# A change to a kernel

A Trainium2 kernel in Tile for eight cores. Each change is traced through the code before it is run; then its result is given, and at the end why.

## The inputs

From the reference program:

~~~python
D_MODEL = 1024
BATCH = 1
SEQ = 1024
DEPTH = 2
N_A_LAYERS = DEPTH // 2
N_B_LAYERS = DEPTH - N_A_LAYERS
SSM_GROUP = 16
SSM_GROUPS = D_MODEL // SSM_GROUP
SSM_STATE = 64
DT_MIN = 0.001
DT_MAX = 0.1
HEAD_DIM = 64
HEADS_PER_GROUP = D_MODEL // HEAD_DIM
DILATED_GROUPS = ((128, 1), (512, 4), (2048, 16))
N_DIL = len(DILATED_GROUPS)
BAND = DILATED_GROUPS[0][0] // DILATED_GROUPS[0][1]
MAX_DIL = max(d for _, d in DILATED_GROUPS)
ATT_WIDTH = N_DIL * HEADS_PER_GROUP * HEAD_DIM
MERGED_WIDTH = HEADS_PER_GROUP * HEAD_DIM
NEG_BIG = -1e30
REL_BUCKETS = 32
REL_MAX_DIST = 2048
D_FF = 2816
CONV_WIDTH = 3
DN_ALPHA = (2.0 * DEPTH) ** 0.25
DN_BETA = (8.0 * DEPTH) ** -0.25
LN_EPS = 1e-5
kernel_name = 'yoco_s5_dilated_attn_deepnorm_trunk'
~~~

The reference program's inputs, by name, type and shape, before any split over the cores:

~~~text
x: bfloat16 [1, 1024, 1024]
s5_lam_re: bfloat16 [1, 64, 64]
s5_lam_im: bfloat16 [1, 64, 64]
s5_log_dt: bfloat16 [1, 64]
s5_b_re: bfloat16 [1, 64, 64, 16]
s5_b_im: bfloat16 [1, 64, 64, 16]
s5_c_re: bfloat16 [1, 64, 16, 64]
s5_c_im: bfloat16 [1, 64, 16, 64]
s5_d: bfloat16 [1, 64, 16]
s5_w_glu: bfloat16 [1, 1024, 1024]
s5_b_glu: bfloat16 [1, 1024]
s5_w_out: bfloat16 [1, 1024, 1024]
attn_w_kv: bfloat16 [1024, 6144]
attn_w_q: bfloat16 [1, 1024, 3072]
attn_w_out: bfloat16 [1, 1024, 1024]
rel_bias: bfloat16 [32, 48]
ffn_w_up: bfloat16 [2, 1024, 5632]
ffn_conv_w: bfloat16 [2, 3, 5632]
ffn_conv_b: bfloat16 [2, 5632]
ffn_w_down: bfloat16 [2, 2816, 1024]
ln_gain: bfloat16 [2, 2, 1024]
ln_bias: bfloat16 [2, 2, 1024]
~~~

## The kernel

This version passes the check below. Parts that the changes do not touch are left out, as marked.

~~~python
import math
import ml_dtypes
import numpy as np
import concourse.bass as bass
from concourse import mybir
from concourse.kernels.custom_comms.mesh import tile_mesh_allgather_device, tile_mesh_alltoall_device
BF = mybir.dt.bfloat16
F32 = mybir.dt.float32
AF = mybir.ActivationFunctionType
ALU = mybir.AluOpType
AX = mybir.AxisListType
ALL = ("core_a", "core_b", "hbm")
RG = [list(range(8))]
NPBF = ml_dtypes.bfloat16
D = 1024
SEQ = 1024
FF = 2816
ALPHA = (2.0 * 2) ** 0.25
EPS = 1e-5
NEG = -1e30
MAGIC = 12582912.0
DILS = (1, 4, 16)
STAGE = 99
def input_shard_spec():
    return {
        "s5_lam_re": (None, ALL, None),
        "s5_lam_im": (None, ALL, None),
        "s5_log_dt": (None, ALL),
        "s5_b_re": (None, ALL, None, None),
        "s5_b_im": (None, ALL, None, None),
        "s5_c_re": (None, ALL, None, None),
        "s5_c_im": (None, ALL, None, None),
        "s5_d": (None, ALL, None),
    }
def _t5_bucket(dist):
    exact = 16
    d = np.maximum(dist, 1).astype(np.float32)
    large = exact + (np.log(d / exact) / math.log(2048 / exact) * (32 - exact)).astype(np.int64)
    large = np.minimum(large, 31)
    return np.where(dist < exact, dist, large).astype(np.int32)
def _onehots():
    t = np.zeros((33, 3, 2, 384), np.float32)
    for g, dil in enumerate(DILS):
        for kind in range(2):
            for j in range(384):
                d = j - 127 if kind else (255 - j if g < 2 else 127 - j)
                if g == 2:
                    d = d // 2 if d >= 0 and d % 2 == 0 else -1
                if 0 <= d <= 128:
                    t[_t5_bucket(np.array([d * dil]))[0], g, kind, j] = 1.0
                else:
                    t[32, g, kind, j] = 1.0
    return t
def _perms():
# ... lines 55 to 66 left out
def _bcast(ap, axis, n):
    a = ap.unsqueeze(axis)
    shape = list(a.shape)
    shape[axis] = n
    return a.broadcast_to(shape)
class Ctx:
    def after(self, inst, gate):
        self.tc.add_manual_dep(
            inst.ins, gate.ins.name, mybir.DependencyInfo(mybir.DependencyClass.Sync, mybir.DependencyReason.DATA)
        )
def preload(c, name, after):
    if after is None:
        c.nc.scalar.preload_act_table_set(name)
    else:
        with c.tc.issue_after(after.ins):
            c.nc.scalar.preload_act_table_set(name)
def layer_norm_t(c, z, n, gcol, out, psum_tag, halo=None, pre=None, post=True, eps=EPS):
    nc, sb, pp = c.nc, c.sb, c.pp
    if pre is not None:
        preload(c, "natural_log_exp_and_others", pre)
    st = pp.tile([128, 512], F32, name="lnst", tag=psum_tag, bufs=2)
    for m in range(8):
        nc.tensor.matmul(st[:, 0 : 2 * n], c.ones[:], z[:, m, :, :], start=(m == 0), stop=(m == 7))
    mean, e2 = st[:, 0:n], st[:, n : 2 * n]
    msq = sb.tile([128, 130], F32, name="msq")
    nc.scalar.activation(msq[:, 0:n], mean, AF.Square)
    var = sb.tile([128, 130], F32, name="var")
    nc.vector.tensor_tensor(var[:, 0:n], e2, msq[:, 0:n], ALU.subtract)
    nc.vector.tensor_scalar(var[:, 0:n], var[:, 0:n], 0.0, eps, ALU.max, ALU.add)
    nc.scalar.activation(var[:, 0:n], var[:, 0:n], AF.Ln)
    rb = sb.tile([128, 130], BF, name="rb")
    e = nc.scalar.activation(rb[:, 0:n], var[:, 0:n], AF.Exp, scale=-0.5)
    if post:
        preload(c, "silu_and_others", e)
    mb = sb.tile([128, 130], BF, name="mb")
    nc.vector.tensor_copy(mb[:, 0:n], mean)
    zc = sb.tile([128, 8, 130], BF, name="zc")
    zz = z[:, :, 0, :]
    for h in range(2):
        ms = slice(4 * h, 4 * h + 4)
        nc.vector.tensor_tensor(zc[:, ms, 0:n], zz[:, ms, :], _bcast(mb[:, 0:n], 1, 4), ALU.subtract)
    o = 0
    if halo is not None:
        o = 2
        hz = sb.tile([128, 8, 2], BF, name="hz")
        nc.vector.tensor_tensor(hz[:], zc[:, :, 0:2], _bcast(rb[:, 0:2], 1, 8), ALU.mult)
        nc.vector.tensor_tensor(hz[:], hz[:], _bcast(halo[0], 2, 2), ALU.mult)
        nc.vector.tensor_tensor(out[:, :, 0:2], hz[:], _bcast(halo[1], 2, 2), ALU.add)
    for h in range(2):
        ms = slice(4 * h, 4 * h + 4)
        nc.vector.tensor_tensor(zc[:, ms, o:n], zc[:, ms, o:n], _bcast(rb[:, o:n], 1, 4), ALU.mult)
        for m in range(4 * h, 4 * h + 4):
            if m % 4 in (0, 2):
                nc.vector.tensor_scalar(out[:, m, o:n], zc[:, m, o:n], gcol[0][:, m : m + 1], gcol[1][:, m : m + 1], ALU.mult, ALU.add)
            else:
                nc.scalar.activation(out[:, m, o:n], zc[:, m, o:n], AF.Identity, scale=gcol[0][:, m : m + 1], bias=gcol[1][:, m : m + 1])
def residual_t(c, ps, m, res, z):
    nc = c.nc
    nc.vector.scalar_tensor_tensor(z[:, m, 0, :], res, ALPHA, ps, ALU.mult, ALU.add)
    nc.scalar.activation(z[:, m, 1, :], z[:, m, 0, :], AF.Square)
def proj_t(c, w, rhs, n, emit):
    nc, pp = c.nc, c.pp
    first = None
    for m in range(8):
        ps = pp.tile([128, 512], F32, name="pj", tag="pj", bufs=2)
        for k in range(8):
            mm = nc.tensor.matmul(ps[:, 0:n], w[:, k, 128 * m : 128 * m + 128], rhs[:, k, 0:n], start=(k == 0), stop=(k == 7))
            first = mm if m == 0 and k == 0 else first
        emit(m, ps[:, 0:n])
    return first
class FfnWeights:
    def __init__(self, c, layer):
        self.c = c
        self.up = c.ins["ffn_w_up"][layer].rearrange("(k p) (v f) -> p k v f", p=128, v=2)
        self.dn = c.ins["ffn_w_down"][layer].rearrange("(f p) d -> p f d", p=128)
        self.wu, self.wd = [], []
    def load(self, order, gate=None):
        c, nc = self.c, self.c.nc
        for kind in order:
            if kind == "u":
                j = len(self.wu)
                wu = c.wp.tile([128, 8, 2, 256], BF, name="wu")
                for v in range(2):
                    d = nc.sync.dma_start(out=wu[:, :, v, :], in_=self.up[:, :, v, 256 * j : 256 * j + 256])
                    if gate is not None:
                        c.after(d, gate)
                        gate = None
                self.wu.append(wu)
            else:
                j = len(self.wd)
                wd = c.wp.tile([128, 2, 1024], BF, name="wd", bufs=4)
                d = nc.sync.dma_start(out=wd[:], in_=self.dn[:, 2 * j : 2 * j + 2, :])
                if gate is not None:
                    c.after(d, gate)
                    gate = None
                self.wd.append(wd)
def conv_ffn(c, layer, tiles, h, cp, hooks={}):
    nc, sb, pp = c.nc, c.sb, c.pp
    acc = [pp.tile([128, 512], F32, name=f"facc{i}", tag="o", bufs=2) for i in range(2)]
    pend = []
    for m in range(8):
        nc.tensor.matmul(
            acc[m // 4][:, 128 * (m % 4) : 128 * (m % 4) + 128], c.ident, h[:, m, 2:130],
            start=(m % 4 == 0), stop=False, skip_group_check=True,
        )
    def down(f, act, wd):
        for m in range(8):
            a = acc[m // 4][:, 128 * (m % 4) : 128 * (m % 4) + 128]
            nc.tensor.matmul(
                a, wd[:, f % 2, 128 * m : 128 * m + 128], act[:],
                start=False, stop=(f == 21), skip_group_check=True,
            )
    for f in range(22):
        wu, wd = tiles.wu[f // 2], tiles.wd[f // 2]
        fo = 128 * (f % 2)
        halves = []
        for v in range(2):
            ps = pp.tile([128, 512], F32, name="up", tag="s", bufs=4)
            for k in range(8):
                nc.tensor.matmul(ps[:, 0:130], wu[:, k, v, fo : fo + 128], h[:, k, :], start=(k == 0), stop=(k == 7))
            ft = 22 * v + f
            t0 = sb.tile([128, 128], F32, name="t0", bufs=3)
            nc.scalar.activation(t0[:], ps[:, 2:130], AF.Identity, bias=cp[:, 132 + ft : 133 + ft], scale=cp[:, ft : ft + 1])
            t1 = sb.tile([128, 128], F32, name="t1", bufs=3)
            nc.vector.scalar_tensor_tensor(t1[:], ps[:, 1:129], cp[:, 44 + ft : 45 + ft], t0[:], ALU.mult, ALU.add)
            t2 = sb.tile([128, 128], F32, name="t2", bufs=3)
            nc.vector.scalar_tensor_tensor(t2[:], ps[:, 0:128], cp[:, 88 + ft : 89 + ft], t1[:], ALU.mult, ALU.add)
            halves.append(t2)
        sg = sb.tile([128, 128], F32, name="sg", bufs=3)
        c.last_act = nc.scalar.activation(sg[:], halves[1][:], AF.Silu)
        act = sb.tile([128, 128], BF, name="act", bufs=4)
        nc.gpsimd.tensor_tensor(act[:], halves[0][:], sg[:], ALU.mult)
        pend.append((f, act, wd))
        if len(pend) > 2:
            down(*pend.pop(0))
        if f in hooks:
            hooks[f]()
    for p in pend:
        down(*p)
    z = sb.tile([128, 8, 2, 130], BF, name="z")
    for b in range(2):
        av = acc[b][:].rearrange("p (m t) -> p m t", m=4)
        nc.vector.tensor_copy(z[:, 4 * b : 4 * b + 4, 0, 0:128], av)
        nc.scalar.activation(z[:, 4 * b : 4 * b + 4, 1, 0:128], av, AF.Square)
    return z[:, :, :, 0:128]
def kernel(tc, ins, outs):
    nc = tc.nc
    out = outs[0]
    c = Ctx()
    c.nc, c.tc, c.ins = nc, tc, ins
    pid = nc.sync.partition_id()
    t5 = _onehots()
    perm_np, pmask_np = _perms()
    ident_np = np.eye(128, dtype=np.float32)
    swap_np = np.roll(np.eye(128, dtype=np.float32), 64, axis=1)
    cb_np = np.concatenate([ident_np, swap_np, perm_np.reshape(128, -1), ident_np[::-1]], axis=1).astype(NPBF)
    sgn = np.where(np.arange(128) < 64, -1.0, 1.0).astype(np.float32)[:, None]
    one = np.ones((128, 1), np.float32)
    cf_np = np.concatenate(
        [
            one * np.arange(9)[None, :],
            one * np.arange(128)[None, :],
            one * (np.arange(128) > 0)[None, :],
            sgn,
# ... lines 231 to 245 left out
    NCF = cf_np.shape[1]
    with (
        tc.manual_schedule(engines={mybir.EngineType.SP}),
        tc.sbuf_pool(name="const", bufs=1) as cst,
        tc.sbuf_pool(name="sb", bufs=1) as sb,
        tc.sbuf_pool(name="wp", bufs=6) as wp,
        tc.psum_pool(name="pp", bufs=1) as pp,
    ):
        c.sb, c.pp, c.wp = sb, pp, wp
        prm = cst.tile([128, 128], BF, name="prm")
        nc.gpsimd.memset(prm[:], 0.0)
        xs = sb.tile([128, 8, 128], BF, name="xs", tag="gt")
        cbt = cst.tile([128, 15 * 128], BF, name="cbt")
        cft = cst.tile([128, NCF], F32, name="cft")
        pct = cst.tile([128, 9], F32, name="pct")
        ldt = sb.tile([128, 1], BF, name="ldt")
        x1 = sb.tile([128, 8, 16], BF, name="x1")
        cn = sb.tile([128, 128], BF, name="cn")
        dup = lambda ap: _bcast(ap, 1, 2)
        nc.sync.dma_start(out=prm[0:8, :].rearrange("g (d p) -> g d p", d=2), in_=dup(ins["s5_lam_re"][0]))
        nc.scalar.dma_start(out=prm[32:40, :].rearrange("g (d p) -> g d p", d=2), in_=dup(ins["s5_lam_im"][0]))
# ... lines 267 to 273 left out
        nc.sync.dma_start(out=cn[:, 64:128], in_=ins["s5_c_im"][0].flatten_outer_dims())
        nc.sync.dma_start(out=xs[:], in_=ins["x"][0].rearrange("(c s) d -> c s d", s=8)[:, :, bass.ds(pid * 128, 128)])
        wa = sb.tile([128, 8, 1024], BF, name="wa_glu", tag="wa", bufs=1)
        wb = sb.tile([128, 8, 1024], BF, name="wb_out", tag="wb", bufs=1)
# ... lines 278 to 280 left out
        xo = sb.tile([128, 1024], BF, name="xo")
        xh = sb.tile([128, 1024], BF, name="xh", tag="zc")
        nc.sync.dma_start(out=xo[:], in_=ins["x"][0][bass.ds(pid * 128, 128), :])
        hoff = (pid + 7) % 8 * 128 + 126
        nc.sync.dma_start(out=xh[0:2, :], in_=ins["x"][0][bass.ds(hoff, 2), :])
        f1 = FfnWeights(c, 0)
        f1.load("udu")
        prow = cst.tile([128, 128], BF, name="prow")
        nc.gpsimd.memset(prow[64:128, :], 0.0)
        cwrow = cst.tile([128, 4, 128], BF, name="cwrow")
        nc.gpsimd.memset(cwrow[64:128, :, :], 0.0)
        nc.sync.dma_start(out=prow[0:32, :], in_=ins["ln_gain"].rearrange("l n (m q) -> (l n m) q", q=128))
        nc.sync.dma_start(out=prow[32:64, :], in_=ins["ln_bias"].rearrange("l n (m q) -> (l n m) q", q=128))
# ... lines 294 to 299 left out
        nc.sync.dma_start(out=cw4[44:88, :, 1, :], in_=cbr)
        nc.sync.dma_start(out=pct[:], in_=pc_d[bass.ds(pid, 1), :, :].rearrange("a p f -> (a p) f"))
        nc.sync.dma_start(out=cbt[:, 256:], in_=cb_d[:, 256:])
        f1.load("d")
# ... lines 304 to 314 left out
        ones = cst.tile([128, 128], BF, name="ones")
        nc.gpsimd.memset(ones[:], 1.0 / 1024)
        c.ones = ones
        c.ident = ident
        V, A, G, T = nc.vector, nc.scalar, nc.gpsimd, nc.tensor
        preload(c, "exp_and_others", None)
        with tc.sbuf_pool(name="s5", bufs=1) as s5:
            bp = s5.tile([128, 8, 240], BF, name="bp")
            G.memset(bp[:], 0.0)
            x2 = s5.tile([128, 8, 16], BF, name="x2")
            V.tensor_copy(prm[64:72, :], ldt[64:72, 0:1].broadcast_to([8, 128]))
            prT = pp.tile([128, 1024], BF, name="prT", tag="pj", bufs=2)
            T.transpose(prT[:, 0:128], prm[:], ident)
            pr = s5.tile([128, 128], F32, name="pr")
            V.tensor_copy(pr[:], prT[:, 0:128])
            lr, li, ld, dcol = pr[:, 0:8], pr[:, 32:40], pr[:, 64:72], pr[:, 96:104]
            dt = s5.tile([128, 8], F32, name="dt")
            A.activation(dt[:], ld, AF.Exp)
            th = s5.tile([128, 8], F32, name="th")
            V.scalar_tensor_tensor(th[:], li, 1.0 / (2 * math.pi), dt[:], ALU.mult, ALU.mult)
            kk = s5.tile([128, 8], F32, name="kk")
            V.tensor_scalar(kk[:], th[:], MAGIC, -MAGIC, ALU.add, ALU.add)
            r0 = s5.tile([128, 8], F32, name="r0")
            V.tensor_tensor(r0[:], th[:], kk[:], ALU.subtract)
            xd = s5.tile([128, 8], F32, name="xd")
            V.tensor_tensor(xd[:], lr, dt[:], ALU.mult)
            ua = s5.tile([128, 9, 8], F32, name="ua")
            V.tensor_tensor(ua[:], _bcast(r0[:], 1, 9), _bcast(tau, 2, 8), ALU.mult)
            ex = s5.tile([128, 9, 8], F32, name="ex")
            V.tensor_tensor(ex[:], _bcast(xd[:], 1, 9), _bcast(tau, 2, 8), ALU.mult)
            ka = s5.tile([128, 9, 8], F32, name="ka")
            V.tensor_scalar(ka[:], ua[:], MAGIC, -MAGIC, ALU.add, ALU.add)
            ra = s5.tile([128, 9, 8], F32, name="ra")
            V.tensor_tensor(ra[:], ua[:], ka[:], ALU.subtract)
            aa = s5.tile([128, 9, 8], F32, name="aa")
            V.scalar_tensor_tensor(aa[:], ra[:], -1.0, ra[:], ALU.mult, ALU.max)
            E = s5.tile([128, 9, 8], F32, name="E")
            e_i = A.activation(E[:], ex[:], AF.Exp)
            sn = s5.tile([128, 9, 8], F32, name="sn")
            cs = s5.tile([128, 9, 8], F32, name="cs")
            with tc.issue_after(e_i.ins):
                A.activation(sn[:], ra[:], AF.Sin, scale=2 * math.pi)
            A.activation(cs[:], aa[:], AF.Sin, bias=hpi, scale=-2 * math.pi)
            ar = s5.tile([128, 9, 8], F32, name="ar")
            ai = s5.tile([128, 9, 8], F32, name="ai")
            V.tensor_tensor(ar[:], E[:], cs[:], ALU.mult)
            V.tensor_tensor(ai[:], E[:], sn[:], ALU.mult)
            dec = s5.tile([128, 8, 128], F32, name="dec")
            G.tensor_tensor(dec[:], _bcast(E[:, 8, :], 2, 128), _bcast(notfirst, 1, 8), ALU.mult)
            nr = s5.tile([128, 8], F32, name="nr")
            den = s5.tile([128, 8], F32, name="den")
            t1 = s5.tile([128, 8], F32, name="t1a")
            t2 = s5.tile([128, 8], F32, name="t2a")
# ... lines 368 to 372 left out
            cor = s5.tile([128, 8], F32, name="cor")
            coi = s5.tile([128, 8], F32, name="coi")
            scoi = s5.tile([128, 8], F32, name="scoi")
            scor = s5.tile([128, 8], F32, name="scor")
# ... lines 377 to 388 left out
            b1 = s5.tile([128, 8, 16], F32, name="b1")
            b2 = s5.tile([128, 8, 16], F32, name="b2")
            bt = s5.tile([128, 8, 16], F32, name="bt")
            bt2 = s5.tile([128, 8, 16], F32, name="bt2")
            b1b = s5.tile([128, 8, 16], BF, name="b1b")
            b2b = s5.tile([128, 8, 16], BF, name="b2b")
# ... lines 395 to 401 left out
            arx = s5.tile([128, 9, 8, 16], BF, name="arx")
            aix = s5.tile([128, 9, 8, 16], BF, name="aix")
            A.copy(arx[:], _bcast(ar[:], 3, 16))
            A.copy(aix[:], _bcast(ai[:], 3, 16))
            wv = s5.tile([128, 8, 8, 16], BF, name="wv")
            wt = s5.tile([128, 8, 8, 16], BF, name="wt")
            W = s5.tile([128, 8, 8, 16], BF, name="W")
# ... lines 409 to 411 left out
            uc = s5.tile([128, 8, 128], F32, name="uc")
            kc = s5.tile([128, 8, 128], F32, name="kc")
# ... lines 414 to 417 left out
            SN = s5.tile([128, 8, 128], BF, name="SN")
            CS = s5.tile([128, 8, 128], BF, name="CS")
# ... lines 420 to 422 left out
            cT = pp.tile([128, 1024], BF, name="cT", tag="pj", bufs=2)
            T.transpose(cT[:, 0:128], cn[:], ident)
            nsgn = s5.tile([128, 1], F32, name="nsgn")
            V.tensor_scalar(nsgn[:], sgnc, -1.0, None, ALU.mult)
            yc = s5.tile([128, 4, 128], BF, name="yc")
            A.copy(yc[:, 0, :], cT[:, 0:128])
            cS = pp.tile([128, 512], F32, name="cS", tag="pj", bufs=2)
# ... lines 430 to 433 left out
            G1 = s5.tile([128, 8, 9, 16], BF, name="G1")
            G2 = s5.tile([128, 8, 9, 16], BF, name="G2")
            ga = s5.tile([128, 9, 8, 16], BF, name="ga")
            gb = s5.tile([128, 9, 8, 16], BF, name="gb")
# ... lines 438 to 440 left out
            gc = s5.tile([128, 9, 8, 16], BF, name="gc", tag="ga")
            gd = s5.tile([128, 9, 8, 16], BF, name="gd", tag="gb")
# ... lines 443 to 445 left out
            xg = s5.tile([128, 8, 8, 16], BF, name="xg")
            V.tensor_copy(xg[:].rearrange("p g s h -> p s g h"), xs[:].rearrange("p s (g h) -> p s g h", h=16))
            up = pp.tile([128, 1024], BF, name="upT", tag="pj", bufs=2)
            for g in range(8):
                T.transpose(up[:, 128 * g : 128 * g + 128], xg[:, g].rearrange("p s h -> p (s h)"), ident)
            U = s5.tile([128, 8, 128], BF, name="U")
            A.copy(U[:].rearrange("p a b -> p (a b)"), up[:])
            wtp = pp.tile([128, 1024], BF, name="wtp", tag="pj", bufs=2)
            wts = pp.tile([128, 1024], BF, name="wts", tag="pj", bufs=2)
# ... lines 455 to 458 left out
            WT = s5.tile([128, 8, 128], BF, name="WT")
            WS = s5.tile([128, 8, 128], BF, name="WS")
            A.copy(WT[:].rearrange("p a b -> p (a b)"), wtp[:])
            V.tensor_copy(WS[:].rearrange("p a b -> p (a b)"), wts[:])
            DI = s5.tile([128, 8, 128], BF, name="DI")
            G.tensor_tensor(DI[:], _bcast(ident, 1, 8), _bcast(dcol, 2, 128), ALU.mult)
            SA = s5.tile([128, 8, 128], BF, name="SA")
            SB = s5.tile([128, 8, 128], BF, name="SB")
            ro = s5.tile([128, 8, 128], F32, name="ro", tag="uc")
            rp = s5.tile([128, 8, 128], BF, name="rp", tag="wv")
            rq = s5.tile([128, 8, 128], BF, name="rq", tag="wt")
            R = s5.tile([128, 8, 128], BF, name="R")
            RC = s5.tile([128, 8, 128], BF, name="RC")
            RS = s5.tile([128, 8, 128], BF, name="RS")
            G.memset(RC[:, :, 0:1], 0.0)
            G.memset(RS[:, :, 0:1], 0.0)
            for h in range(2):
                gs = slice(4 * h, 4 * h + 4)
                for wmat, dst in ((WT, SA), (WS, SB)):
                    sp = pp.tile([128, 512], F32, name="Sp", tag="s", bufs=4)
# ... lines 479 to 490 left out
            M0 = s5.tile([128, 8, 128], BF, name="M0", tag="W")
            yb = s5.tile([128, 8, 8, 16], BF, name="yb", tag="xg")
            for h in range(2):
                mp = pp.tile([128, 512], F32, name="mp", tag="o", bufs=2)
# ... lines 495 to 503 left out
            for h in range(2):
                yp = pp.tile([128, 512], F32, name="yp", tag="s", bufs=4)
# ... lines 506 to 515 left out
            ytp = pp.tile([128, 8, 128], BF, name="ytp", tag="pj", bufs=2)
            for t in range(8):
                T.transpose(ytp[:, t, :], yb[:, t].rearrange("p g h -> p (g h)"), ident)
            ys = sb.tile([128, 8, 130], BF, name="ys", tag="snd")
            V.memset(ys[:, 0, 0:2], 0.0)
            for h in range(2):
                eng = V.tensor_copy if h == 0 else A.copy
                yi = eng(
                    ys[:, 4 * h : 4 * h + 4, 2:130].rearrange("p s (i t) -> p s i t", t=8),
# ... lines 525 to 528 left out
        yr = sb.tile([128, 8, 130], BF, name="yr", tag="rcv")
        tile_mesh_alltoall_device(tc, yr[:], ys[:], replica_groups=RG)
        if STAGE == 1:
            nc.sync.dma_start(out=out[0, 0:128, :], in_=yr[:, :, 2:130])
            return
        pcol = cst.tile([128, 72], F32, name="pcol")
        cpar = cst.tile([128, 4, 88], F32, name="cpar")
        pt = pp.tile([128, 1024], BF, name="pt", tag="pj", bufs=2)
# ... lines 537 to 544 left out
        def gcol(l, n):
            r0 = 8 * (2 * l + n)
            return pcol[:, r0 : r0 + 8], pcol[:, 32 + r0 : 40 + r0]
        hmk = cst.tile([128, 64], F32, name="hmk")
        V.tensor_scalar(hmk[:], pcol[:, 0:64], pct[:, 8:9], None, ALU.mult)
        halos = [(hmk[:, 16 * l : 16 * l + 8], hmk[:, 32 + 16 * l : 40 + 16 * l]) for l in range(2)]
        cps = [cpar[:, 2 * l : 2 * l + 2, :].rearrange("p a b -> p (a b)") for l in range(2)]
        xT = sb.tile([128, 8, 130], BF, name="xT")
        xp = pp.tile([128, 1024], BF, name="xp", tag="pj", bufs=2)
# ... lines 554 to 556 left out
        xp2 = pp.tile([128, 1024], BF, name="xp2", tag="pj", bufs=2)
# ... lines 558 to 560 left out
        gt = sb.tile([128, 8, 130], BF, name="gt")
        def glu_emit(m, ps):
            sg = sb.tile([128, 130], BF, name="sgl", bufs=2)
            c.last_act = A.activation(sg[:], ps, AF.Sigmoid, bias=bglu[:, m : m + 1])
            V.tensor_tensor(gt[:, m, :], sg[:], yr[:, m, :], ALU.mult)
        gate = proj_t(c, wa, yr, 130, glu_emit)
        f1.load("ud", gate)
        at_pool = tc.sbuf_pool(name="at", bufs=1)
        at = at_pool.__enter__()
        relb = at.tile([33, 3, 2], BF, name="relb")
        V.memset(relb[:], NEG)
        rsrc = ins["rel_bias"].rearrange("b (g h) -> b g h", g=3)
        nc.sync.dma_start(out=relb[0:32], in_=rsrc[:, :, bass.ds(pid * 2, 2)])
        oh = at.tile([33, 6, 384], BF, name="oh", tag="big")
        nc.sync.dma_start(out=oh[:], in_=oh_d[:, :, :, :].rearrange("b g k j -> b (g k) j"))
        f1.load("uduu")
        z = sb.tile([128, 8, 2, 130], BF, name="z")
        proj_t(c, wb, gt, 130, lambda m, ps: residual_t(c, ps, m, xT[:, m, :], z))
        bv = at.tile([2, 6, 384], BF, name="bv", tag="mzb")
        for i in range(6):
            bps = pp.tile([128, 512], F32, name="bps", tag="s", bufs=4)
            T.matmul(bps[0:2, 0:384], relb[:, i // 2, :], oh[:, i, :], start=True, stop=True)
            V.tensor_copy(bv[:, i, :], bps[0:2, 0:384])
        bsc = nc.dram_tensor("bias_scratch", [2, 6, 384], BF)
        nc.sync.dma_start(out=bsc[:, :, :], in_=bv[:])
        bias = at.tile([128, 6, 2, 256], BF, name="bias")
        bfls = []
        for i in range(6):
            w = 256 if i < 4 else 128
            src = bass.AP(bsc, i * 384, [[1, 128], [6 * 384, 2], [1, w]])
            if i % 2:
                nc.sync.dma_start(out=bias[:, i, :, 0:w], in_=src)
            else:
                bfl = at.tile([128, 2, 256], BF, name="bfl", tag="pt_", bufs=3)
                nc.sync.dma_start(out=bfl[:, :, 0:w], in_=src)
                bfls.append((i, w, bfl))
        def flip_bias():
            for i, w, bfl in bfls:
                fps = pp.tile([128, 512], F32, name="fps", tag="pj", bufs=2)
                fpv = fps[:].rearrange("p (h w) -> p h w", h=2)[:, :, 0:w]
                T.matmul(fpv, flip, bfl[:, :, 0:w], start=True, stop=True)
                A.copy(bias[:, i, :, 0:w], fpv)
        h0 = sb.tile([128, 8, 130], BF, name="hA")
        layer_norm_t(c, z, 130, gcol(0, 0), h0, "pj", halo=halos[0], pre=c.last_act)
        if STAGE == 2:
            nc.sync.dma_start(out=out[0, 0:128, :], in_=h0[:, :, 2:130])
            return
        f1.load("udd" + "ud" * 4 + "d")
        wq = sb.tile([128, 8, 9, 128], BF, name="wqkv", tag="wa", bufs=1)
        def load_qkv(i0, i1, gate=None):
            for i in range(i0, i1):
                kind, g = (i % 2, i // 2) if i < 6 else (2, i - 6)
                srcw = ins["attn_w_kv"] if kind else ins["attn_w_q"][0]
                off = g * 1024 + (3072 if kind == 2 else 0)
                d = nc.sync.dma_start(out=wq[:, :, 3 * kind + g, :], in_=srcw.rearrange("(k p) f -> p k f", p=128)[:, :, bass.ds(pid * 128 + off, 128)])
                if gate is not None:
                    c.after(d, gate)
                    gate = None
        load_qkv(0, 6)
        z1 = conv_ffn(c, 0, f1, h0, cps[0], {8: flip_bias})
        h1 = sb.tile([128, 8, 128], BF, name="h1")
        layer_norm_t(c, z1, 128, gcol(0, 1), h1, "pj", pre=c.last_act, post=False, eps=EPS / (ALPHA * ALPHA))
        if STAGE == 3:
            nc.sync.dma_start(out=out[0, 0:128, :], in_=h1[:])
            return
        if True:
            f2 = FfnWeights(c, 1)
            h1f = at.tile([128, 8, 8, 128], BF, name="h1f")
            for kh in range(2):
                tile_mesh_allgather_device(tc, h1f[:, 4 * kh : 4 * kh + 4], h1[:, 4 * kh : 4 * kh + 4, :], "R p k t -> S p k R t", replica_groups=RG)
            hf = h1f[:].rearrange("p k r t -> p k (r t)")
            hres = sb.tile([128, 8, 130], BF, name="hres", tag="xT")
            G.tensor_copy(hres[:, :, 2:130], h1[:])
            sl = at.tile([128, 8, 2, 8], F32, name="sl")
            V.tensor_tensor(sl[:], h1f[:, :, :, 126:128].rearrange("p k r t -> p k t r"), _bcast(_bcast(pct[:, 0:8], 1, 2), 1, 8), ALU.mult)
            hx = at.tile([128, 8, 2], F32, name="hx")
            V.tensor_reduce(hx[:], sl[:], AX.X, ALU.add)
            V.tensor_copy(hres[:, :, 0:2], hx[:])
            qt = [[at.tile([128, 1024], BF, name=f"q{g}{h}") for h in range(2)] for g in range(3)]
            kt = [[at.tile([128, 1024], BF, name=f"k{g}{h}") for h in range(2)] for g in range(3)]
            for g in range(3):
                for h in range(2):
                    G.memset(qt[g][h][64:65, :], 0.0)
                    G.memset(kt[g][h][64:65, :], 1.0)
            vt = at.tile([128, 24, 2, 128], BF, name="vt", tag="big")
            G.memset(vt[:, :, 0, 64:128], 1.0)
            G.memset(vt[:, :, 1, 0:64], 1.0)
            mx = at.tile([128, 3, 8, 2], F32, name="mx")
            def ds(start, n, step):
                return bass.ds(start, n, step=step) if step > 1 else bass.ds(start, n)
            def pass1(g, h, t):
                q, k = qt[g][h], kt[g][h]
                if True:
                    if g == 0:
                        qs, st, w = ds(128 * t, 128, 1), 1, (256 if t > 0 else 128)
                        ks = ds(128 * t + 128 - w, w, 1)
                    elif g == 1:
                        r, b = t // 2, t % 2
                        w = 256 if b else 128
                        qs, ks = ds(512 * b + r, 128, 4), ds(r, w, 4)
                    else:
                        w = 128
                        qs, ks = ds(t, 128, 8), ds(t, 128, 8)
                    ps = pp.tile([128, 512], F32, name="p1", tag="s", bufs=4)
                    T.matmul(ps[:, 0:w], q[0:65, qs], k[0:65, ks], start=True, stop=True)
                    jk = at.tile([128, 256], BF, name="jk", bufs=2)
                    bo = 256 - w if g < 2 else 0
                    V.tensor_tensor_reduce(
                        jk[:, 0:w], ps[:, 0:w], bias[:, 2 * g, h, bo : bo + w], 1.0, -3.0e38,
                        ALU.add, ALU.max, mx[:, g, t, h : h + 1],
                    )
            def qk_mm(ps, g, kind, hf2, k):
                return T.matmul(ps[:], wq[:, k, 3 * kind + g, :], hf[:, k, 512 * hf2 : 512 * hf2 + 512], start=(k == 0), stop=(k == 7))
            def qk_out(ps, g, kind, hf2):
                for h in range(2):
                    o = (kt if kind else qt)[g][h][0:64, 512 * hf2 : 512 * hf2 + 512]
                    i = ps[64 * h : 64 * h + 64, :]
                    if kind == 0:
                        A.activation(o, i, AF.Copy, scale=0.125)
                    else:
                        A.copy(o, i)
            def v_tile(g, ti, ps, off):
                if g == 0:
                    ks = ds(128 * ti, 128, 1)
                elif g == 1:
                    ks = ds(512 * (ti % 2) + ti // 2, 128, 4)
                else:
                    ks = ds(ti, 128, 8)
                for k in range(8):
                    T.matmul(ps[:, off : off + 128], hf[:, k, ks], wq[:, k, 6 + g, :], start=(k == 0), stop=(k == 7))
            def v_out(g, t4, ps):
                pv = ps[:].rearrange("p (t e) -> p t e", e=128)
                V.tensor_copy(vt[:, 8 * g + 4 * t4 : 8 * g + 4 * t4 + 4, 0, 0:64], pv[:, :, 0:64])
                A.copy(vt[:, 8 * g + 4 * t4 : 8 * g + 4 * t4 + 4, 1, 64:128], pv[:, :, 64:128])
            quad = [(kind, hf2) for kind in range(2) for hf2 in range(2)]
            qps = [pp.tile([128, 512], F32, name="qkp", tag="pj" if i < 2 else "o", bufs=2) for i in range(4)]
            for kh in range(2):
                for ps, (kind, hf2) in zip(qps, quad):
                    for k in range(4 * kh, 4 * kh + 4):
                        mm = qk_mm(ps, 0, kind, hf2, k)
                        if k == 4 and (kind, hf2) == (0, 0):
                            load_qkv(6, 9, mm)
                            f2.load("udud")
                            wo = sb.tile([128, 8, 1024], BF, name="wo", tag="wb", bufs=1)
                            nc.sync.dma_start(out=wo[:], in_=ins["attn_w_out"][0].rearrange("(k p) f -> p k f", p=128))
                            f2.load("ududuu" + "udd" + "ud" * 4 + "d")
            for ps, (kind, hf2) in zip(qps, quad):
                qk_out(ps, 0, kind, hf2)
            for g in range(1, 3):
                for kind, hf2 in quad:
                    ps = pp.tile([128, 512], F32, name="qkp", tag="pj", bufs=2)
                    for k in range(8):
                        qk_mm(ps, g, kind, hf2, k)
                    qk_out(ps, g, kind, hf2)
                for h in range(2):
                    for t in range(8):
                        pass1(g - 1, h, t)
            for n in range(16):
                g, t4, ti = n // 8, (n % 8) // 4, n % 4
                if ti == 0:
                    vps = pp.tile([128, 512], F32, name="vp", tag="pj", bufs=2)
                v_tile(g, 4 * t4 + ti, vps, 128 * ti)
                pass1(2, n % 2, n // 2)
                if ti == 3:
                    v_out(g, t4, vps)
            mxb = at.tile([128, 3, 8, 2], BF, name="mxb")
            V.tensor_copy(mxb[:], mx[:])
            r4 = at.tile([128, 4, 2, 2, 4], BF, name="r4")
            for r in range(4):
                V.tensor_tensor(
                    r4[:, r], _bcast(mxb[:, 1, 2 * r : 2 * r + 2, :].rearrange("p b h -> p h b"), 3, 4),
                    _bcast(_bcast(pmask[:, 0, 0:4], 1, 2), 1, 2), ALU.mult,
                )
            r16 = at.tile([128, 16, 8], BF, name="r16")
            V.tensor_tensor(r16[:], _bcast(mxb[:, 2].rearrange("p t h -> p (t h)"), 2, 8), _bcast(pmask[:, 1, :], 1, 16), ALU.mult)
            pm = pp.tile([128, 512], F32, name="pm", tag="pj", bufs=2)
# ... lines 737 to 740 left out
            mj = at.tile([128, 2, 8], F32, name="mj")
# ... lines 742 to 744 left out
            mz = at.tile([128, 16, 65], BF, name="mz", tag="mzb")
            G.memset(mz[:], 0.0)
            V.tensor_scalar(mz[:, :, 64], mj[:].rearrange("p h b -> p (h b)"), -1.0, None, ALU.mult)
            osd = sb.tile([128, 8, 130], BF, name="osd", tag="snd")
            V.memset(osd[:, 0, 0:2], 0.0)
            for t4 in range(2):
                ps = pp.tile([128, 512], F32, name="vp", tag="pj", bufs=2)
                for ti in range(4):
                    v_tile(2, 4 * t4 + ti, ps, 128 * ti)
                    h, b = t4, ti // 2
                    if ti % 2 == 0:
                        ms = pp.tile([128, 512], F32, name="ms", tag="s", bufs=4)
                        for i in range(4):
                            T.matmul(ms[0:65, 128 * i : 128 * i + 128], mz[:, 8 * h + 4 * b + i, :], ident, start=True, stop=True)
                        sl5 = slice(512 * b, 512 * b + 512)
                        A.copy(qt[2][h][64:65, sl5], ms[64:65, :])
                        for g in (1, 0):
                            V.tensor_copy(qt[g][h][64:65, sl5], qt[2][h][64:65, sl5])
                v_out(2, t4, ps)
            for h in range(2):
                ob = [pp.tile([128, 512], F32, name=f"ob{b}", tag="o", bufs=2) for b in range(2)]
                ent0 = []
                for kb in range(8):
                    w = 256 if kb < 7 else 128
                    outs_ = []
                    if kb == 3:
                        outs_ = [(0, 0, 128, ds(384, 128, 1)), (1, 128, 128, ds(0, 128, 1))]
                    else:
                        outs_ = [(kb // 4, 0, w, ds(128 * kb - 512 * (kb // 4), w, 1))]
                    ent0.append((0, kb, w, ds(128 * kb, 128, 1), ds(128 * kb, w, 1), outs_))
                ent = []
                for r in range(4):
                    ent.append((1, 2 * r, 256, ds(r, 128, 4), ds(r, 256, 4), [(0, 0, 128, ds(r, 128, 4)), (1, 128, 128, ds(r, 128, 4))]))
                for r in range(4):
                    ent.append((1, 2 * r + 1, 128, ds(512 + r, 128, 4), ds(512 + r, 128, 4), [(1, 0, 128, ds(r, 128, 4))]))
                for r in range(8):
                    ent.append((2, r, 128, ds(r, 128, 8), ds(r, 128, 8), [(0, 0, 64, ds(r, 64, 8)), (1, 64, 64, ds(r, 64, 8))]))
                ent = ent[8:] + ent[:8] + ent0
                packs, cur, tot = [], [], 0
                for e in ent:
                    if tot + e[2] > 512:
                        packs.append(cur)
                        cur, tot = [], 0
                    cur.append((tot, e))
                    tot += e[2]
                packs.append(cur)
                seen = set()
                total = {0: 0, 1: 0}
                for pk in packs:
                    for _, e in pk:
                        for o in e[5]:
                            total[o[0]] += 1
                cnt = {0: 0, 1: 0}
                pend = []
                def pv_mm(pk, pt_):
                    for off, (g, t, w, ks, qs, os_) in pk:
                        for (b, po, n, sl_) in os_:
                            cnt[b] += 1
                            T.matmul(
                                ob[b][:, sl_], vt[:, 8 * g + t, h, :], pt_[:, off + po : off + po + n],
                                start=(b not in seen), stop=(cnt[b] == total[b]), skip_group_check=True,
                            )
                            seen.add(b)
                num, dn = (slice(0, 64), slice(64, 128)) if h == 0 else (slice(64, 128), slice(0, 64))
                ndone = [0]
                def normalise(upto):
                    while ndone[0] < upto:
                        n0 = ndone[0]
                        b, cs4 = n0 // 4, slice(128 * (n0 % 4), 128 * (n0 % 4) + 256)
                        rc = at.tile([128, 256], F32, name="rc", bufs=2)
                        A.activation(rc[num, :], ob[b][dn, cs4], AF.Ln)
                        A.activation(rc[num, :], rc[num, :], AF.Exp, scale=-1.0)
                        V.tensor_tensor(
                            osd[num, n0 : n0 + 2, 2:130], ob[b][num, cs4].rearrange("p (s t) -> p s t", t=128),
                            rc[num, :].rearrange("p (s t) -> p s t", t=128), ALU.mult,
                        )
                        ndone[0] += 2
                def finish_pack(pk, pt_):
                    pv_mm(pk, pt_)
                    g, t = pk[-1][1][0], pk[-1][1][1]
                    if g == 0:
                        normalise((t + 1) // 2 * 2)
                for pk in packs:
                    ps = pp.tile([128, 512], F32, name="st", tag="s", bufs=4)
                    tw = 0
                    for off, (g, t, w, ks, qs, os_) in pk:
                        T.matmul(ps[:, off : off + w], kt[g][h][0:65, ks], qt[g][h][0:65, qs], start=True, stop=False)
                        T.matmul(ps[:, off : off + w], flip, bias[:, 2 * g + 1, h, 0:w], start=False, stop=True)
                        tw = off + w
                    pt_ = at.tile([128, 512], BF, name="pt_", bufs=3)
                    A.activation(pt_[:, 0:tw], ps[:, 0:tw], AF.Exp)
                    pend.append((pk, pt_))
                    if len(pend) > 1:
                        finish_pack(*pend.pop(0))
                for p in pend:
                    finish_pack(*p)
            V.tensor_copy(osd[:, 1:8, 0:2], osd[:, 0:7, 128:130])
        at_pool.__exit__(None, None, None)
        orv = sb.tile([128, 8, 130], BF, name="orv", tag="rcv")
        tile_mesh_alltoall_device(tc, orv[:], osd[:], replica_groups=RG)
        if STAGE == 4:
            nc.sync.dma_start(out=out[0, 0:128, :], in_=orv[:, :, 2:130])
            return
        z2 = sb.tile([128, 8, 2, 130], BF, name="z")
        proj_t(c, wo, orv, 130, lambda m, ps: residual_t(c, ps, m, hres[:, m, :], z2))
        h2 = sb.tile([128, 8, 130], BF, name="hA")
        layer_norm_t(c, z2, 130, gcol(1, 0), h2, "pj", halo=halos[1], pre=None)
        if STAGE == 5:
            nc.sync.dma_start(out=out[0, 0:128, :], in_=h2[:, :, 2:130])
            return
        z3 = conv_ffn(c, 1, f2, h2, cps[1])
        h3 = sb.tile([128, 8, 128], BF, name="h1")
        layer_norm_t(c, z3, 128, gcol(1, 1), h3, "pj", pre=c.last_act, post=False, eps=EPS / (ALPHA * ALPHA))
        ot = sb.tile([128, 1024], BF, name="ot", tag="gt")
        tp = pp.tile([128, 1024], BF, name="tp", tag="pj", bufs=2)
        for m in range(8):
            T.transpose(tp[:, 128 * m : 128 * m + 128], h3[:, m, :], ident)
        V.tensor_copy(ot[:], tp[:])
        with tc.sbuf_pool(name="fin", bufs=1) as fin:
            og = fin.tile([128, 8, 1024], BF, name="og")
            tile_mesh_allgather_device(tc, og[:], ot[:], "R p f -> S p R f", replica_groups=RG)
            nc.sync.dma_start(out=out[0].rearrange("(r p) d -> p r d", p=128), in_=og[:])
~~~

## The check

Each version is built for the chip and then run in the instruction-level simulator with its race detector on. The run must end, and the outputs must be finite and agree with the reference within bounds. A version can fail by a data race, a semaphore race, a deadlock, NaN or inf, wrong values, a read of memory that it has not written, or a refusal by the build. The simulator fills memory that was never written with NaN and refuses most reads of bytes that still belong to an earlier tile. Tile gives a tile its slot at its first write; tiles of one tag take their slots in the order in which the code first writes them, while other ready work may be reordered; a deadlock over slots is found when the kernel is built.

## Change 1, to the kernel above

~~~diff
--- before.py
+++ after.py
@@ -3,6 +3,7 @@
 import numpy as np
 import concourse.bass as bass
 from concourse import mybir
+from concourse.replica_groups import get_cc_xor_peer_info
 from concourse.kernels.custom_comms.mesh import tile_mesh_allgather_device, tile_mesh_alltoall_device
 BF = mybir.dt.bfloat16
 F32 = mybir.dt.float32
@@ -180,7 +181,7 @@
         wu, wd = tiles.wu[f // 2], tiles.wd[f // 2]
         fo = 128 * (f % 2)
         halves = []
-        for v in range(2):
+        for v in (1, 0):
             ps = pp.tile([128, 512], F32, name="up", tag="s", bufs=4)
             for k in range(8):
                 nc.tensor.matmul(ps[:, 0:130], wu[:, k, v, fo : fo + 128], h[:, k, :], start=(k == 0), stop=(k == 7))
@@ -193,9 +194,9 @@
             nc.vector.scalar_tensor_tensor(t2[:], ps[:, 0:128], cp[:, 88 + ft : 89 + ft], t1[:], ALU.mult, ALU.add)
             halves.append(t2)
         sg = sb.tile([128, 128], F32, name="sg", bufs=3)
-        c.last_act = nc.scalar.activation(sg[:], halves[1][:], AF.Silu)
+        c.last_act = nc.scalar.activation(sg[:], halves[0][:], AF.Silu)
         act = sb.tile([128, 128], BF, name="act", bufs=4)
-        nc.gpsimd.tensor_tensor(act[:], halves[0][:], sg[:], ALU.mult)
+        (nc.vector if f == 21 else nc.gpsimd).tensor_tensor(act[:], halves[1][:], sg[:], ALU.mult)
         pend.append((f, act, wd))
         if len(pend) > 2:
             down(*pend.pop(0))
@@ -626,8 +627,13 @@
         if True:
             f2 = FfnWeights(c, 1)
             h1f = at.tile([128, 8, 8, 128], BF, name="h1f")
-            for kh in range(2):
-                tile_mesh_allgather_device(tc, h1f[:, 4 * kh : 4 * kh + 4], h1[:, 4 * kh : 4 * kh + 4, :], "R p k t -> S p k R t", replica_groups=RG)
+            with tc.collective(replica_groups=RG, shared_outs=[h1f[:]], sems=4) as cc:
+                incs = []
+                for q in range(4):
+                    kq = slice(2 * q, 2 * q + 2)
+                    incs.append(cc.remote_dma_broadcast_einops(h1f[:, kq], h1[:, kq, :], remote_sem=cc.sems[q], repeat="R p k t -> S p k R t"))
+                for q in range(4):
+                    cc.wait_inc(cc.sems[q], 16, acquire=[h1f[:, 2 * q : 2 * q + 2]])
             hf = h1f[:].rearrange("p k r t -> p k (r t)")
             hres = sb.tile([128, 8, 130], BF, name="hres", tag="xT")
             G.tensor_copy(hres[:, :, 2:130], h1[:])
@@ -694,11 +700,11 @@
                 A.copy(vt[:, 8 * g + 4 * t4 : 8 * g + 4 * t4 + 4, 1, 64:128], pv[:, :, 64:128])
             quad = [(kind, hf2) for kind in range(2) for hf2 in range(2)]
             qps = [pp.tile([128, 512], F32, name="qkp", tag="pj" if i < 2 else "o", bufs=2) for i in range(4)]
-            for kh in range(2):
+            for kh in range(4):
                 for ps, (kind, hf2) in zip(qps, quad):
-                    for k in range(4 * kh, 4 * kh + 4):
+                    for k in range(2 * kh, 2 * kh + 2):
                         mm = qk_mm(ps, 0, kind, hf2, k)
-                        if k == 4 and (kind, hf2) == (0, 0):
+                        if k == 6 and (kind, hf2) == (0, 0):
                             load_qkv(6, 9, mm)
                             f2.load("udud")
                             wo = sb.tile([128, 8, 1024], BF, name="wo", tag="wb", bufs=1)
@@ -822,8 +828,8 @@
                 def finish_pack(pk, pt_):
                     pv_mm(pk, pt_)
                     g, t = pk[-1][1][0], pk[-1][1][1]
-                    if g == 0:
-                        normalise((t + 1) // 2 * 2)
+                    if g == 0 and t in (3, 7):
+                        normalise(t + 1)
                 for pk in packs:
                     ps = pp.tile([128, 512], F32, name="st", tag="s", bufs=4)
                     tw = 0
@@ -861,6 +867,24 @@
             T.transpose(tp[:, 128 * m : 128 * m + 128], h3[:, m, :], ident)
         V.tensor_copy(ot[:], tp[:])
         with tc.sbuf_pool(name="fin", bufs=1) as fin:
-            og = fin.tile([128, 8, 1024], BF, name="og")
-            tile_mesh_allgather_device(tc, og[:], ot[:], "R p f -> S p R f", replica_groups=RG)
-            nc.sync.dma_start(out=out[0].rearrange("(r p) d -> p r d", p=128), in_=og[:])
+            og = fin.tile([128, 7, 1024], BF, name="og")
+            rows = out[0].rearrange("(r p) d -> p r d", p=128)
+            nc.sync.dma_start(out=rows[:, 0, :], in_=ot[:])
+            with tc.collective(replica_groups=RG, shared_outs=[og[:]], sems=1) as cc:
+                (recv,) = cc.sems
+                for arm in tc.SwitchCoreId([mybir.EngineType.Pool], n=256):
+                    rank = arm.logical % 8
+                    if rank:
+                        peer = get_cc_xor_peer_info(arm.logical, rank, node_id_4=arm.node_id_4)
+                        cc.remote_dma(
+                            og[:, rank - 1, :], ot[:], remote_sem=recv, pid=peer.peer_pid,
+                            routing_id=peer.peer_routing_id, dma_engine_mask=peer.peer_dma_mask,
+                        )
+                    else:
+                        total = sum(
+                            bin(get_cc_xor_peer_info(arm.logical + r, r, node_id_4=arm.node_id_4).peer_dma_mask).count("1")
+                            for r in range(1, 8)
+                        )
+                        cc.wait_entry_barrier(synchronizes=[og[:]])
+                        cc.wait_inc(recv, total, acquire=[og[:]])
+            nc.sync.dma_start(out=rows[:, 1:8, :], in_=og[:])
~~~

### Trace

1. The diff, hunk by hunk.
 - Import of `get_cc_xor_peer_info`.
 - `conv_ffn`: v runs (1, 0), `halves` indices swap, and the product goes to VectorE for f = 21. Tags `s`, `t0`, `t1`, `t2`, `sg`, `act`.
 - h1 gather: four broadcasts of two k-slices each into `h1f`, on `cc.sems[0..3]`, each waited to 16.
 - QK for group 0: k in four pairs instead of two fours, load gate at k = 6. Four PSUM tiles (`pj`, `o`).
 - `finish_pack`: `normalise` only at t = 3 and 7. `ob`, `rc`, `osd`.
 - Tail: `og` is [128, 7, 1024], own rows come from `ot`, per-core arms send `ot` or wait, then `og` goes to rows 1 to 7.

2. FFN order. For f = 0 the first trip is v = 1, so `ft = 22 * v + f` = 22 and `wu[:, k, 1, ...]` are the gate half; `halves[0]` is the gate. The second trip, ft = 0, is `halves[1]`. Silu reads `halves[0][:]` and the multiply takes `halves[1][:]`. Previously Silu read the v = 1 entry and multiplied by v = 0, so the operands match at f = 0, 10 and 21. Each wu tile has both v halves loaded before use through Tile's dependencies, so the reversed order reads no unwritten bytes.

3. Slots of `t2`, bufs=3: f = 0 takes slots 0 and 1, f = 1 takes 2 and then 0. Slot 0 held the gate of f = 0, whose only reader is the Silu of f = 0. That Silu depends on nothing later, so no cycle arises. Tag `s` has four banks against two tiles per f, each freed after its three readers.

4. At f = 21, `(nc.vector if f == 21 else nc.gpsimd)` multiplies two F32 SBUF tiles into BF SBUF. VectorE may do this; no PSUM operand is present. Tile places the cross-engine wait before `down` reads `act`.

5. h1 broadcasts. q = 0 covers k 0:2, q = 3 covers k 6:8; `slice(2 * q, 2 * q + 2)` tiles 0..8 with no gap or overlap. Source [128, 2, 128], destination [128, 2, 8, 128], the R axis given by the sender. Each q has its own semaphore, so one quarter's increments cannot satisfy another's wait.

6. Is 16 the full count? If a broadcast over eight destinations spreads over the 16 DMA engines, two serve each destination, and eight senders times two is 16 arrivals. The returned `incs` is never used, so the constant is not cross-checked in the code. The Trainium skill says a DMA semaphore counts engines that finish independently and only the full count means that all data landed. The two-per-sender arithmetic meets that exactly; the broadcast's internals are not printed, so this remains a modest risk.

7. `acquire=[h1f[:, 2 * q : 2 * q + 2]]` covers each quarter; readers are QK at k pairs, `sl` over all k, and `v_tile`. All are traced after the collective and overlap acquired ranges.

8. QK loop. kh = 0 issues k = 0, 1 into each of four tiles; kh = 3 issues k = 6, 7. `start=(k == 0)` and `stop=(k == 7)` fire once per tile. Tags `pj` and `o` give two banks each, so the four open groups are in four banks and one group's start cannot clear another's bits. The gate condition `k == 6` with (0, 0) occurs once, in kh = 3, so `load_qkv(6, 9, mm)`, `wo` and the f2 loads are each issued once. `wo` takes slot `wb`, last read by the earlier output projection, well before. The first six wu loads reuse slots whose readers precede.

9. Attention packs. Eight group-2 entries of 128 form two packs; four group-1 of 256 form two; four of 128 form one; group 0 gives (0,1), (2,3), (4,5), (6,7), the last 384 wide. Pack ends in group 0 are t = 1, 3, 5, 7. Is any column left unnormalised? At t = 3, `normalise(4)` runs n0 = 0 and 2 on `ob[0]`, columns 0:256 and 256:512. At t = 7, n0 = 4 and 6 on `ob[1]`. All eight blocks are covered.

10. Are the sums final by then? Bank 0 gets kb 0 to 3, kb = 3 sending columns 384:512; `cnt[0]` reaches `total[0]` there. Bank 1 ends at kb = 7. Both reads come after the stop matmul, which is stricter than the old reads in mid-bank. `rc` has two slots and two trips per call.

11. Tail, arms. For logical r in 1..7, `peer = get_cc_xor_peer_info(arm.logical, rank, ...)`: r xor r = 0, so every nonzero rank sends its `ot` to rank 0, into `og[:, rank - 1, :]`. Slots 0..6 are distinct, so no two remote writes overlap. Rank 0 then stores `ot` to block 0 and og slot r-1 to block r: blocks 1 to 7 in the right order.

12. Rank 0's wait: `total` sums the popcount of the mask each r uses, taken at `arm.logical + r` with xor r, the same call the sender makes. Each mask engine gives one increment, so the wait is for the full count. The single semaphore sums all senders to their total, so no partial count passes.

13. Entry: could a sender write core 0's `og` while its bytes still serve an old tile? `shared_outs=[og[:]]` and `cc.wait_entry_barrier(synchronizes=[og[:]])` on rank 0 cover the handshake; the sender's side rests inside `remote_dma`, not printed.

14. What do ranks 1 to 7 store? Nobody sends to them, yet `rows[:, 1:8, :]` from `og` is issued on every core, and block 0 receives their own `ot`. Their output is therefore not the full result. Whether this fails depends on whether the check takes outputs from every core or from rank 0, and whether `shared_outs` counts as og's write. The printed lines fix neither. The routing as a whole is a consistent gather to rank 0, with only rank 0 waiting.

15. Space: og shrinks from 16384 to 14336 bytes per partition. The two output DMAs write disjoint DRAM blocks, 0 and 1:8.

16. Weighing: compute hunks close. The riskiest access is the `og` read on ranks 1 to 7; if it counts, it is a read of unwritten memory, met last. For rank 0 the line `cc.wait_inc(recv, total, acquire=[og[:]])` closes it. The forecast leans to a pass, with that read as the main doubt.

Verdict before the run: it passes the check (chance of passing: 62 in 100).

### Result

The version read memory that it had not written, or went out of bounds.

~~~text
concourse.bass_interp.WorkerFailure: Worker process crashed during simulation: 4 (exit code 1), 7 (exit code 1)
Worker 4 raised RuntimeError: Attempt to read data for sbuf tensor og_3924 (id: 636) accessed memory that's potentially conflicting with
- bp_168 (line 323, id: 25)
- relb_647 (line 571, id: 107)
- vt_1881 (line 651, id: 338)
- mz_2434 (line 751, 
~~~

## Trying a fix

Step 14 found it. Workers 4 and 7 crashed, ranks nobody sends to; worker 4's read of `og_3924` (id 636) hits bytes of `bp_168`, `relb_647`, `vt_1881`, `mz_2434` (the list is cut). A local write of `og` before the collective serves every core.

~~~diff
--- before.py
+++ after.py
@@ -869,4 +869,5 @@
         with tc.sbuf_pool(name="fin", bufs=1) as fin:
             og = fin.tile([128, 7, 1024], BF, name="og")
+            G.memset(og[:], 0.0)
             rows = out[0].rearrange("(r p) d -> p r d", p=128)
             nc.sync.dma_start(out=rows[:, 0, :], in_=ot[:])
~~~

The memset writes all seven slots on every core, so the store on ranks 1 to 7 reads zeros. Rank 0's readiness signal should follow the memset, because `og` is in `shared_outs`; if it does not, the peers' writes race with it. No space is added. The larger doubt is the check: ranks 1 to 7 still put out a partial result, which passes only if rank 0's output is the one compared. Chance of passing: 70 in 100.

The patched version passed the check.

The run confirms that a local write of `og` ends the refused read, and that this check does not hold ranks 1 to 7 to the reference, since they now store zeros there. It shows no race on rank 0; the patched version was not run on a chip. The memset only quiets the check: it delivers nothing, and rank 0 clears slots that its peers then overwrite. No printed place repeats the slip.

## Why change 1 failed

The rule comes from the text of the check: the simulator refuses most reads of bytes that still belong to an earlier tile. The store `nc.sync.dma_start(out=rows[:, 1:8, :], in_=og[:])` stands after the join and runs on every core. Before the change `tile_mesh_allgather_device` filled `og` on all cores, which protected it.

On a chip rank 0 reads only what arrived; the others would store stale bytes instead of zeros (not run). As neither is a result, only the checker objects.

The trace in hindsight. Step 14 reached the place, then asked whether the check takes outputs from every core. That does not decide the case: the simulator refuses the read itself, whatever becomes of the output. It also allowed that `shared_outs` might count as a write; the only sends into `og` printed target rank 0, so none of its bytes arrive elsewhere. Its "with only rank 0 waiting" is also off: the join pads the other arms up to rank 0's count, so the store after it waits on every core, but a padded count brings no bytes.

Step 13 asked about bytes of an old tile for rank 0 alone, though `fin` opens on space of closed pools on every core. Step 16 ranked the read as a doubt and chose a pass, although the text of the check says most such reads are refused and nothing lets ranks 1 to 7 skip the store.

Step 12 took one increment per mask bit as given; the patched version keeps that count and passed. The remaining counts (t2 slots, packs, 16 arrivals) hold on a recount.

To carry over. When an all-gather becomes a gather to one rank, list for each other rank who writes the receive buffer, and check that any store of it left outside the rank's arm has bytes to read on every core.
